# A change to a kernel

A Trainium2 kernel in raw Bass. Each change is traced through the code before it is run; then its result is given, and at the end why.

## The inputs

From the reference program:

~~~python
D_MODEL = 1024
BATCH = 1
SEQ = 512
DEPTH = 1
DEC_BATCH = 8
DEC_SEQ = 16
PAST_LEN = 512
CHUNK = 64
N_HEADS = 8
HEAD_DIM = 64
ATTN_WIDTH = N_HEADS * HEAD_DIM
CONV_WIDTH = 512
CONV_K = 3
Q_BLOCK = 128
N_GROUPS = 4
EXPERTS_PER_GROUP = 4
N_EXPERTS = N_GROUPS * EXPERTS_PER_GROUP
TOP_K = 2
D_EXPERT = 512
PLE_DIM = 256
EPS = 1e-6
IN_SIZES = (ATTN_WIDTH, ATTN_WIDTH, ATTN_WIDTH, CONV_WIDTH, CONV_WIDTH, CONV_WIDTH, D_MODEL, D_MODEL)
IN_TOTAL = sum(IN_SIZES)
kernel_name = "stickbreak_shortconv_hmoe_stream_step"
_drawn_inputs = setup_inputs
def setup_inputs(seed: int = 0) -> dict:
    key = jax.random.key(seed)
    ks = jax.random.split(key, 32)
    def nrm(k, shape, scale=1.0):
        return jax.random.normal(k, shape, jnp.float32) * scale
    L = DEPTH
    return {
        'x_prompt': nrm(ks[0], (BATCH, SEQ, D_MODEL)),
        'x_sample': nrm(ks[1], (DEC_BATCH, DEC_SEQ, D_MODEL)),
        'cache_k': nrm(ks[2], (L, DEC_BATCH, PAST_LEN, N_HEADS, HEAD_DIM)),
        'cache_v': nrm(ks[3], (L, DEC_BATCH, PAST_LEN, N_HEADS, HEAD_DIM)),
        'state_conv': nrm(ks[4], (L, DEC_BATCH, CONV_K - 1, CONV_WIDTH)),
        'p_prompt': nrm(ks[5], (L, BATCH, SEQ, PLE_DIM)),
        'p_sample': nrm(ks[6], (L, DEC_BATCH, DEC_SEQ, PLE_DIM)),
        'ln_mix': 1.0 + nrm(ks[7], (L, D_MODEL), 0.05),
        'w_in': nrm(ks[8], (L, D_MODEL, IN_TOTAL), D_MODEL ** -0.5),
        'q_norm': 1.0 + nrm(ks[9], (L, HEAD_DIM), 0.05),
        'k_norm': 1.0 + nrm(ks[10], (L, HEAD_DIM), 0.05),
        'conv_w': nrm(ks[11], (L, CONV_K, CONV_WIDTH), CONV_K ** -0.5),
        'w_attn_branch': nrm(ks[12], (L, ATTN_WIDTH, D_MODEL), ATTN_WIDTH ** -0.5),
        'w_conv_branch': nrm(ks[13], (L, CONV_WIDTH, D_MODEL), CONV_WIDTH ** -0.5),
        'w_out': nrm(ks[14], (L, D_MODEL, D_MODEL), D_MODEL ** -0.5),
        'ln_ffn': 1.0 + nrm(ks[15], (L, D_MODEL), 0.05),
        'w_router_group': nrm(ks[16], (L, D_MODEL, N_GROUPS), D_MODEL ** -0.5),
        'b_router_group': nrm(ks[17], (L, N_GROUPS), 0.01),
        'w_router_expert': nrm(ks[18], (L, D_MODEL, N_EXPERTS), D_MODEL ** -0.5),
        'b_router_expert': nrm(ks[19], (L, N_EXPERTS), 0.01),
        'w_exp_gate': nrm(ks[20], (L, N_EXPERTS, D_MODEL, D_EXPERT), D_MODEL ** -0.5),
        'w_exp_up': nrm(ks[21], (L, N_EXPERTS, D_MODEL, D_EXPERT), D_MODEL ** -0.5),
        'w_exp_down': nrm(ks[22], (L, N_EXPERTS, D_EXPERT, D_MODEL), D_EXPERT ** -0.5),
        'ln_ple': 1.0 + nrm(ks[23], (L, D_MODEL), 0.05),
        'w_ple_gate': nrm(ks[24], (L, D_MODEL, D_MODEL), D_MODEL ** -0.5),
        'w_ple_proj': nrm(ks[25], (L, PLE_DIM, D_MODEL), PLE_DIM ** -0.5),
    }
def setup_inputs(seed=0):
    import zlib
    import numpy as np
    out = dict(_drawn_inputs(seed))
    spreads = {}
    factors = {'q_norm': 4.24, 'b_router_group': 11.064, 'b_router_expert': 5.901, 'ln_ple': 7.294}
    for name, (base, spread) in spreads.items():
        noise = np.random.default_rng([zlib.crc32(name.encode()), seed]).standard_normal(out[name].shape)
        drawn = base * np.exp(spread * noise) if base else spread * noise
        out[name] = __import__('jax').numpy.asarray(drawn.astype(out[name].dtype))
    for name, factor in factors.items():
        out[name] = (out[name] * factor).astype(out[name].dtype)
    return out
~~~

## The kernel

This version passes the check below. Parts that the changes do not touch are left out, as marked.

~~~python
from contextlib import ExitStack
import numpy as np
import concourse.bass as bass
from concourse import mybir
F32, F32R, BF16, I32 = mybir.dt.float32, mybir.dt.float32r, mybir.dt.bfloat16, mybir.dt.int32
ACT, ALU, AX = mybir.ActivationFunctionType, mybir.AluOpType, mybir.AxisListType
P = 128
D = 1024
KD = D // P
TP, B, TS = 512, 8, 16
T = TP + B * TS
NT = T // P
W = 512
KW = W // P
H, HD = 8, 64
HP = H // 2
PAST = 512
KB = PAST // P
NG, EG = 4, 4
NE = NG * EG
FE = 512
PLE = 256
EPS = 1e-6
C = 128
OV_TILES = (T - C) // P
RING = 4
W_IN_COLS = [0, 1, 2, 4, 5, 3]
U_A, U_C, U_D, U_P, U_M, U_G = 0, 24, 48, 56, 58, 250
CH_A, CH_C, CH_D, CH_P, CH_G = 0, 6, 14, 16, 18
NSTREAM = 12
G_X, G_STATE, G_QK, G_CONV, G_PLE, G_R, G_F = 0, 10, 11, 21, 22, 27, 37
class Unit:
    def __init__(self, c, stride=0, k=0):
        self.c, self.stride, self.k, self.slot = c, stride, k, c % RING
    def plus(self, n):
        return Unit(self.c + n, self.stride, self.k)
    def count(self, less=0):
        return (self.c + 1 - less) + self.stride * self.k
    def turn16(self):
        return 16 * (self.c // RING + 1) + 16 * (self.stride // RING) * self.k
    def mm(self, less=0):
        return 5 * (self.c + 1 - less) + 5 * self.stride * self.k
def program(nc, I, O):
    ctx = ExitStack()
    with ctx:
        base = 16512
        cursor = [base]
        def at(name, shape, dt, off):
            return nc.alloc_sbuf_tensor_at(name, shape, dt, offset=off)
        def size(shape, dt=F32):
            n = 2 if dt == BF16 else 4
            for s in shape[1:]:
                n *= s
            return (n + 31) // 32 * 32
        def sb(name, shape, dt=F32):
            t = at(name, shape, dt, cursor[0])
            cursor[0] += size(shape, dt)
            return t
        class Region:
            def __init__(self, nbytes):
                self.start = cursor[0]
                self.end = self.start + nbytes
                cursor[0] += nbytes
            def lay(self, *specs):
                off, out = self.start, []
                for name, shape, dt in specs:
                    out.append(at(name, shape, dt, off))
                    off += size(shape, dt)
                assert off <= self.end, (specs, off, self.end)
                return out if len(out) > 1 else out[0]
# ... lines 71 to 73 left out
        before = sb("before", [P, P], BF16)
# ... lines 75 to 108 left out
        slotf = sb("slotf", [P, 4, 2, NT])
# ... lines 110 to 121 left out
        XR = Region(NT * D * 4)
        HT = Region(2 * KD * T * 4)
        CT = Region(2 * KW * T * 4)
        AT = Region(2 * KW * T * 4)
        QK = Region(2 * KW * T * 4)
        VV = Region(NT * W * 4)
        TAIL = Region(229344 - cursor[0])
# ... lines 129 to 138 left out
        up, us = TAIL.lay(("up", [P, KW, 2 + TP], F32), ("us", [P, KW, B, 2 + TS], F32))
# ... lines 140 to 162 left out
        NYG = 4
        yg = at("yg", [P, NYG, D], F32, VV.start)
        hn3, eo = QK.lay(("hn3", [P, 2, D], F32), ("eo", [P, 4, W], F32))
        bank = [ctx.enter_context(nc.psum_tensor(f"bank{i}", [P, 512], F32)) for i in range(8)]
        Xd = nc.dram_tensor("moe_rows", ((NE * C) + NE * OV_TILES * P, D), F32, kind="Internal").ap()
        Yd = nc.dram_tensor("moe_out", ((NE * C) + NE * OV_TILES * P, D), F32, kind="Internal").ap()
        def sem(name):
            return ctx.enter_context(nc.semaphore(name))
# ... lines 171 to 178 left out
        s_lo = sem("weights_lo")
# ... lines 180 to 254 left out
        s_o_pe = sem("overflow_products")
        s_o_act = sem("overflow_scalar")
        s_o_dve = sem("overflow_vector")
        s_o_st = sem("overflow_stored")
# ... lines 259 to 263 left out
        def load_unit(sp, u, src):
            if u.c >= RING:
                sp.wait_ge(s_lo, u.count(RING))
            sp.dma_start(raw[:, u.slot], src).then_inc(s_raw[u.slot], 16)
        def split_hi(act, u):
            act.wait_ge(s_raw[u.slot], u.turn16())
            if u.c >= RING:
                act.wait_ge(s_mm, u.mm(RING))
            nc.scalar.activation(whi[:, u.slot], raw[:, u.slot], ACT.Copy).then_inc(s_hi, 1)
        def split_lo(dve, u):
            dve.wait_ge(s_hi, u.count())
            nc.vector.tensor_tensor(out=wlo[:, u.slot], in0=raw[:, u.slot], in1=whi[:, u.slot].bitcast(F32),
                                    op=ALU.subtract).then_inc(s_lo, 1)
        def three(pe, out, a_hi, a_lo, b_hi, b_lo, first, last):
            pe.matmul(out, a_hi, b_hi, start=first, stop=False, skip_group_check=True)
            pe.matmul(out, a_lo, b_hi, start=False, stop=False, skip_group_check=True)
            return pe.matmul(out, a_hi, b_lo, start=False, stop=last, skip_group_check=True)
        def ring_bank(g):
            return bank[5 + g % 3]
        def rows(w, k0, col):
            return w[k0 * P:(k0 + 2) * P, col:col + W].rearrange("(k p) c -> p k c", p=P)
        def flat(name):
            return I[name].rearrange("o k n -> (o k) n")
        @block.sync
        def _(sp):
# ... lines 289 to 305 left out
            def cache(b, par, reuse):
                if reuse > 0:
                    sp.wait_ge(s_kt, 4 * b)
                sp.dma_start(kc[:, :, :], ck[:, bass.ds(b, 1)].rearrange("p o kb c -> p (o kb) c")).then_inc(s_kc, 16)
                if reuse > 1:
                    sp.wait_ge(s_avs, b - 1)
                sp.dma_start(vc[:, par], cv[:, bass.ds(b, 1)].rearrange("p o kb c -> p (o kb) c")).then_inc(s_vcl[par], 16)
                sp.dma_start(vn[:, par], vnew[bass.ds(b, 1)].rearrange("o s c -> s (o c)")).then_inc(s_vcl[par], 16)
# ... lines 314 to 350 left out
            dwn = I["w_exp_down"].rearrange("o e (k p) f -> p (o e) k f", p=P)
            def gate_up_src(e, j):
                return gup[j // 4][:, bass.ds(e, 1), 2 * (j % 4):2 * (j % 4) + 2].rearrange("p o k f -> p (o k) f")
            def down_src(e, j):
                return dwn[:, bass.ds(e, 1), 2 * (j % 2):2 * (j % 2) + 2,
                           (j // 2) * W:(j // 2 + 1) * W].rearrange("p o k f -> p (o k) f")
            for j in range(4):
                load_unit(sp, Unit(U_M + j), gate_up_src(0, j))
            sp.wait_ge(s_scat, 16 * 2 * NT)
            for e in range(2):
                sp.dma_start(xe[:, e], Xd[e * C:(e + 1) * C, :]).then_inc(s_xe[e], 16)
            for j in range(4, 8):
                load_unit(sp, Unit(U_M + j), gate_up_src(0, j))
            def expert_loads(e, par, rows_next=True):
                for j in range(4):
                    load_unit(sp, Unit(U_M - 4 + j, NSTREAM, e), gate_up_src(e, j))
                if rows_next:
                    sp.wait_ge(s_xt, 2 * e)
                    sp.dma_start(xe[:, 1 - par], Xd[bass.ds((e + 1) * C, C), :]).then_inc(s_xe[1 - par], 16)
                for j in range(4, 8):
                    load_unit(sp, Unit(U_M - 4 + j, NSTREAM, e), gate_up_src(e, j))
                for j in range(4):
                    load_unit(sp, Unit(U_M + 4 + j, NSTREAM, e), down_src(e - 1, j))
            with sp.Fori(0, NE // 2 - 1) as i:
                expert_loads(2 * i + 1, 1)
                expert_loads(2 * i + 2, 0)
            expert_loads(NE - 1, 1, rows_next=False)
            for j in range(4):
                load_unit(sp, Unit(U_G - 4 + j), down_src(NE - 1, j))
            sp.wait_ge(s_flag, 1)
            over = sp.value_load(flag[0:1, 0:1], min_val=0, max_val=1)
            with sp.If(over > 0):
                with sp.Fori(0, NE) as e:
                    with sp.Fori(0, OV_TILES) as o:
                        n = e * OV_TILES + o
                        sp.wait_ge(s_o_act, 3 * n + 3)
                        sp.dma_start(xe[:, 0], Xd[bass.ds(NE * C + n * P, P), :]).then_inc(s_o_x, 16)
                        for j in range(12):
                            if j >= RING:
                                sp.wait_ge(s_o_pe, 14 * n + j - 2)
                            sp.dma_start(raw[:, j % RING], gate_up_src(e, j) if j < 8 else down_src(e, j - 8)
                                         ).then_inc(s_o_raw[j % RING], 16)
            sp.dma_start(lnb[:, :], I["ln_ple"].to_broadcast([P, D])).then_inc(s_ln, 16)
            for i in range(8):
                load_unit(sp, Unit(U_G + i), rows(flat("w_ple_gate"), 2 * (i % 4), (i // 4) * W))
            for i in range(2 * NT):
                n, t = i // NT, i % NT
                dst = (O[0].rearrange("o (t p) d -> p (o t) d", p=P)[:, t] if t < NT - 1
                       else O[1].rearrange("b s d -> (b s) d"))
                sp.wait_ge(s_eo, i + 1)
                sp.dma_start(dst[:, n * W:(n + 1) * W], eo[:, i % 4]).then_inc(s_out[i % 4], 16)
            for i in range(4):
                sp.wait_ge(s_out[i], 16 * len(range(i, 2 * NT, 4)))
            sp.wait_ge(s_ko[0], 16 * 2)
            sp.wait_ge(s_ko[1], 16 * 3)
            sp.wait_ge(s_vout, 16 * NT)
            sp.wait_ge(s_ncvo, 32)
        @block.gpsimd
        def _(pool):
            pl_ = nc.gpsimd
            for tile, value in ((ident, 0.0), (um, -1.0), (neg, -1.0), (before, 1.0), (onesb, 1.0), (ones1, 1.0),
                                (mhalf, -0.5), (zero, 0.0)):
                pl_.memset(tile[:], value).then_inc(s_made, 1)
            pl_.memset(qbd[:], 0.0).then_inc(s_made, 1)
            pl_.iota(desc[:], pattern=[[-1, 4]], base=4, channel_multiplier=0,
                     allow_small_or_imprecise_dtypes=True).then_inc(s_made, 1)
            pl_.iota(eidx[:], pattern=[[1, NE]], base=0, channel_multiplier=0,
                     allow_small_or_imprecise_dtypes=True).then_inc(s_made, 1)
            pool.wait_ge(s_made, 11)
            pl_.affine_select(out=ident[:], in_=ident[:], compare_op=ALU.not_equal, fill=1.0, base=0,
                              pattern=[[-1, P]], channel_multiplier=1).then_inc(s_made, 1)
            pl_.affine_select(out=um[:], in_=um[:], compare_op=ALU.is_ge, fill=0.0, base=0,
                              pattern=[[-1, P]], channel_multiplier=1).then_inc(s_made, 1)
            pl_.affine_select(out=before[:], in_=before[:], compare_op=ALU.is_gt, fill=0.0, base=0,
                              pattern=[[1, P]], channel_multiplier=-1).then_inc(s_made, 1)
            with nc.allow_non_contiguous_dma(reason="small weights"):
                pool.dma_start(qkg[:, 0], I["q_norm"].to_broadcast([P, HD])).then_inc(s_const, 16)
                pool.dma_start(qkg[:, 1], I["k_norm"].to_broadcast([P, HD])).then_inc(s_const, 16)
            step = [0]
            def link(ins):
                step[0] += 1
                ins.then_inc(s_pc, 1)
                pool.wait_ge(s_pc, step[0])
            def row_rms(i):
                pool.wait_ge(s_sq, i + 1)
                link(pl_.tensor_scalar(rms[:, i:i + 1], ss[:, i:i + 1], 1.0 / D, EPS, ALU.mult, ALU.add))
                pl_.tensor_tensor(rr[:, i:i + 1], rms[:, i:i + 1], mhalf[:, 0:1], ALU.pow).then_inc(s_r, 1)
            for t in range(NT):
                row_rms(t)
            pool.wait_ge(s_const, 32)
            link(pl_.tensor_scalar(qkg[:, 0], qkg[:, 0], HD ** -0.5, 1.0, ALU.mult, ALU.mult))
            with nc.allow_non_contiguous_dma(reason="small weights"):
                for j in range(3):
# ... lines 444 to 455 left out
            def store_k(n):
                t = n - NT
                pool.wait_ge(s_qn2, n + 1)
                pool.dma_start(kp[:, t] if t < NT - 1 else ks, qn2[:, n % 2]).then_inc(s_ko[n % 2], 16)
            for n in range(2 * NT):
                pool.wait_ge(s_free, n + 1)
                if n:
                    pool.wait_ge(s_ssq, n)
                pl_.tensor_tensor(sqb[:, 0], zb[:, n % 2], zb[:, n % 2], ALU.mult).then_inc(s_qsq, 1)
                pool.wait_ge(s_ssq, n + 1)
                link(pl_.tensor_scalar(msq[:, n], ssq[:, n], 1.0 / HD, EPS, ALU.mult, ALU.add))
                pl_.tensor_tensor(rq[:, n], msq[:, n], mhalf[:, :], ALU.pow).then_inc(s_rq, 1)
                if n > NT:
# ... lines 469 to 473 left out
            with pool.Fori(0, NE) as e:
                pool.dma_start(Xd[bass.ds(e * C, C), :].rearrange("r (a b) -> r a b", b=P),
                               zero[:, None, :].to_broadcast([P, D // P, P])).then_inc(s_zero, 16)
            pool.wait_ge(s_free, 5 * 5)
            pl_.tensor_copy(cpk[:, :, 0:2], up[:, :, TP:TP + 2]).then_inc(s_cpk, 1)
# ... lines 479 to 497 left out
            def mask_softplus(b):
                pool.wait_ge(s_sps, 2 * b + 2)
                pl_.affine_select(out=spn[:], in_=spn[:], compare_op=ALU.is_gt, fill=0.0, base=0,
                                  pattern=[[0, H], [1, TS]], channel_multiplier=-1).then_inc(s_spn, 1)
            def mask_weights(b, par):
                pool.wait_ge(s_eas, 2 * b + 2)
                pl_.affine_select(out=an[:, par], in_=an[:, par], compare_op=ALU.is_gt, fill=0.0, base=0,
                                  pattern=[[0, H], [1, TS]], channel_multiplier=-1).then_inc(s_ams, 1)
# ... lines 506 to 517 left out
            with pool.If(over > 0):
                with pool.Fori(0, NE * OV_TILES) as o:
                    pool.dma_start(Xd[bass.ds(NE * C + o * P, P), :].rearrange("r (a b) -> r a b", b=P),
                                   zero[:, None, :].to_broadcast([P, D // P, P])).then_inc(s_zero, 16)
                pool.wait_ge(s_zero, 16 * (NE + NE * OV_TILES))
            pool.wait_ge(s_slot, 1)
            for t in range(NT):
                for k in range(2):
                    pool.indirect_dma_start(out=Xd[:, :], out_offset=bass.IndirectOffsetOnAxis(
                        ap=slot[:, k, t:t + 1], axis=0), in_=h2[:, t, :], in_offset=None).then_inc(s_scat, 16)
            def store_y(e, par):
                pool.wait_ge(s_y, 2 * e + 2)
                pool.dma_start(Yd[bass.ds(e * C, C), :], y[:, par]).then_inc(s_yo[par], 16)
# ... lines 531 to 533 left out
            with pool.If(over > 0):
                pl_.tensor_tensor(free_[0:1], ones1[0:1], ones1[0:1], ALU.add).then_inc(s_o_free, 1)
                with pool.Fori(0, NE * OV_TILES) as o:
                    pool.wait_ge(s_o_act, 3 * o + 6)
                    pool.dma_start(Yd[bass.ds(NE * C + o * P, P), :], y[:, 0]).then_inc(s_o_st, 16)
                    pool.wait_ge(s_o_st, 16 * o + 16)
                    pl_.tensor_tensor(free_[0:1], ones1[0:1], ones1[0:1], ALU.add).then_inc(s_o_free, 1)
            pool.wait_ge(s_yo[0], 16 * NE // 2)
            pool.wait_ge(s_yo[1], 16 * NE // 2)
            def gather(i, n_rows):
                if i >= 2 * NT:
                    return
                if i >= NYG:
                    pool.wait_ge(s_yu, i - NYG + 1)
                pool.indirect_dma_start(out=yg[:, i % NYG, :], out_offset=None, in_=Yd[0:n_rows, :],
                                        in_offset=bass.IndirectOffsetOnAxis(ap=slot[:, i % 2, i // 2:i // 2 + 1], axis=0)
                                        ).then_inc(s_yg[i % NYG], 16)
            def gather_all(n_rows):
                for i in range(NYG):
                    gather(i, n_rows)
                for t in range(NT):
                    gather(NYG + 2 * t, n_rows)
                    gather(NYG + 2 * t + 1, n_rows)
                    row_rms(2 * NT + t)
            at_step = step[0]
            with pool.If(over > 0):
                gather_all(NE * C + NE * OV_TILES * P)
            step[0] = at_step
            with pool.Else():
                gather_all(NE * C)
        @block.scalar
        def _(act):
            sc = nc.scalar
            hi = lambda u: split_hi(act, Unit(u))
            def square(i, out, wait_sem, value):
                act.wait_ge(wait_sem, value)
                if i % NT:
                    act.wait_ge(s_sq, i)
                sc.activation(out[:, :], x[:, i % NT], ACT.Square, accum_out=ss[:, i:i + 1]).then_inc(s_sq, 1)
# ... lines 573 to 576 left out
            def norm_hi(g, t, half):
                act.wait_ge(s_tr, g + 1)
                sc.activation(hh[:, 4 * half:4 * half + 4, t * P:(t + 1) * P],
                              ring_bank(g)[:, :].rearrange("p (k t) -> p k t", k=4), ACT.Copy).then_inc(s_trh, 1)
# ... lines 581 to 642 left out
            def keys_out(b):
                for kb in range(2):
                    act.wait_ge(s_kt, 4 * b + kb + 1)
                    act.wait_ge(s_zs, b)
                    sc.activation(ktc[:, kb], bank[kb][:, :].rearrange("p (h t) -> p h t", h=HP), ACT.Copy).then_inc(s_kta, 1)
            def logs(b, par):
                zs, zn = bank[4 + par][:, :], bank[6 + par][0:TS, 0:P]
                act.wait_ge(s_zs, b + 1)
                act.wait_ge(s_sps, 2 * b)
                sc.activation(tms[:], zs, ACT.Abs).then_inc(s_lns, 1)
                sc.activation(tmpn[:], zn, ACT.Abs).then_inc(s_lns, 1)
                act.wait_ge(s_lns, 6 * b + 2)
                sc.activation(tms[:], tms[:], ACT.Exp, scale=-1.0).then_inc(s_lns, 1)
                sc.activation(tmpn[:], tmpn[:], ACT.Exp, scale=-1.0).then_inc(s_lns, 1)
                act.wait_ge(s_lns, 6 * b + 4)
                sc.activation(tms[:], tms[:], ACT.Ln, bias=1.0).then_inc(s_lns, 1)
                sc.activation(tmpn[:], tmpn[:], ACT.Ln, bias=1.0).then_inc(s_lns, 1)
            def weights(b, par):
                act.wait_ge(s_accs, b + 1)
                act.wait_ge(s_avs, b)
                sc.activation(a_s[par][:], bank[4 + par][:, :], ACT.Exp).then_inc(s_eas, 1)
                sc.activation(an[:, par], bank[6 + par][0:TS, 0:P], ACT.Exp).then_inc(s_eas, 1)
# ... lines 665 to 723 left out
            def rows_hi(e):
                for half in range(2):
                    act.wait_ge(s_xt, 2 * e + half + 1)
                    sc.activation(xh[:, 4 * half:4 * half + 4], bank[4 + half][:, :].rearrange("p (k t) -> p k t", k=4),
                                  ACT.Copy).then_inc(s_xh, 1)
            def silu(e, last_gate_unit):
                act.wait_ge(s_mm, last_gate_unit.mm())
                act.wait_ge(s_hm, e)
                sc.activation(si[:, :], bank[0][:, :], ACT.Silu).then_inc(s_si, 1)
            def hidden_hi(e):
                act.wait_ge(s_ht, e + 1)
                sc.activation(mh[:, :, :], bank[6][:, :].rearrange("p (k t) -> p k t", k=4), ACT.Copy).then_inc(s_hth, 1)
            def out_rows(n, e, par, turn, unit):
                act.wait_ge(s_mm, unit.mm())
                act.wait_ge(s_yo[par], 16 * turn)
                sc.activation(y[:, par, n * W:(n + 1) * W], bank[2 + n][:, :], ACT.Copy).then_inc(s_y, 1)
# ... lines 740 to 745 left out
            rows_hi(1)
            def expert_scalar(e, par, turn, rows_next=True):
                u = lambda j: Unit(U_M - 4 + j, NSTREAM, e)
                for j in range(4, 8):
# ... lines 750 to 773 left out
            with act.If(over > 0):
                act.wait_ge(s_yo[0], 16 * NE // 2)
                act.wait_ge(s_hm, NE)
                sc.activation(si[:, 0:1], ss[:, 0:1], ACT.Copy).then_inc(s_o_act, 3)
                act.wait_ge(s_o_act, 3)
                with act.Fori(0, NE * OV_TILES) as o:
                    act.wait_ge(s_o_pe, 14 * o + 5)
                    sc.activation(si[:, :], bank[0][:, :], ACT.Silu).then_inc(s_o_act, 1)
                    act.wait_ge(s_o_free, o + 1)
                    for n in range(2):
                        act.wait_ge(s_o_pe, 14 * o + 12 + 2 * n)
                        sc.activation(y[:, 0, n * W:(n + 1) * W], bank[2 + n][:, :], ACT.Copy).then_inc(s_o_act, 1)
            for i in range(4):
                hi(U_G + i)
# ... lines 788 to 804 left out
        def _(dve):
            ve = nc.vector
            lo = lambda u: split_lo(dve, Unit(u))
            step = [0]
            def link(ins):
                step[0] += 1
                ins.then_inc(s_vc, 1)
                dve.wait_ge(s_vc, step[0])
            def tt(out, a, b, op):
                return ve.tensor_tensor(out=out, in0=a, in1=b, op=op)
            def norm_rows(i, out):
                dve.wait_ge(s_r, i + 1)
                return ve.scalar_tensor_tensor(out=out, in0=x[:, i % NT], scalar=rr[:, i:i + 1], in1=lnb[:, :],
                                               op0=ALU.mult, op1=ALU.mult)
            def norm_lo(g, t, half):
                dve.wait_ge(s_trh, trh(g))
                dst = (slice(4 * half, 4 * half + 4), slice(t * P, (t + 1) * P))
                tt(hl[:, dst[0], dst[1]], ring_bank(g)[:, :].rearrange("p (k t) -> p k t", k=4),
                   hh[:, dst[0], dst[1]].bitcast(F32), ALU.subtract).then_inc(s_trf, 1)
            def trh(g):
                return g + 1 if g < 10 else 10 + g - G_PLE + 1 if g < G_R else 15 + g - G_F + 1
# ... lines 826 to 841 left out
            def head_sums(n):
                dve.wait_ge(s_qsq, n + 1)
                ve.tensor_reduce(out=ssq[:, n], in_=sqb[:, 0].rearrange("p (h d) -> p h d", h=H), axis=AX.X,
                                 op=ALU.add).then_inc(s_ssq, 1)
                dve.wait_ge(s_rq, n + 1)
                if n:
                    dve.wait_ge(s_qn2, n)
                tt(qn1[:, 0].rearrange("p (h d) -> p h d", h=H), zb[:, n % 2].rearrange("p (h d) -> p h d", h=H),
                   rq[:, n, :, None].to_broadcast([P, H, HD]), ALU.mult).then_inc(s_qn1, 1)
            def head_normed(n):
                if n >= 2:
                    dve.wait_ge(s_tr, G_QK + n - 1)
                if n >= NT + 2:
                    dve.wait_ge(s_ko[n % 2], 16 * ((n - NT) // 2))
                dve.wait_ge(s_qn1, n + 1)
                tt(qn2[:, n % 2].rearrange("p (h d) -> p h d", h=H), qn1[:, 0].rearrange("p (h d) -> p h d", h=H),
                   qkg[:, n // NT, None, :].to_broadcast([P, H, HD]), ALU.mult).then_inc(s_qn2, 1)
            def qk_out(n):
                g = G_QK + n
                dve.wait_ge(s_tr, g + 1)
                dst = (qT if n < NT else kT)[:, :, (n % NT) * P:(n % NT + 1) * P]
                ve.tensor_copy(dst, ring_bank(g)[:, :].rearrange("p (j t) -> p j t", j=KW)).then_inc(s_trf, 1)
# ... lines 864 to 892 left out
            for j in range(NT):
                dve.wait_ge(s_mm, 5 * 20 if j >= 3 else 5 * 19 + j + 1)
                if j < KW:
                    tt(up[:, j, 2:2 + TP], bank[j][:, :], ccT[:, j, 0:TP], ALU.mult).then_inc(s_free, 1)
                else:
                    for jj in range(KW):
                        ins = tt(us[:, jj, :, 2:2 + TS], bank[4][:, jj * P:(jj + 1) * P].rearrange("p (b s) -> p b s", b=B),
                                 ccT[:, jj, TP:T].rearrange("p (b s) -> p b s", b=B), ALU.mult)
                    ins.then_inc(s_free, 1)
            lo(23)
# ... lines 903 to 905 left out
            def conv(j):
                outs = (yc[:, j, 0:TP], yc[:, j, TP:T].rearrange("p (b s) -> p b s", b=B))
                ins_ = (lambda s: up[:, j, s:s + TP], lambda s: us[:, j, :, s:s + TS])
                for s in range(3):
                    for n in range(2):
                        if s == 0:
                            ins = ve.tensor_scalar(outs[n], ins_[n](0), convw[:, 0, j:j + 1], None, ALU.mult)
                        else:
                            ins = ve.scalar_tensor_tensor(out=outs[n], in0=ins_[n](s), scalar=convw[:, s, j:j + 1],
                                                          in1=outs[n], op0=ALU.mult, op1=ALU.add)
                    link(ins)
            for j in range(KW):
                conv(j)
                if j < 3:
                    lo(24 + j)
            for j in range(NT):
                dve.wait_ge(s_mm, 5 * 24 if j >= 3 else 5 * 23 + j + 1)
                if j < KW:
                    tt(ccT[:, j, 0:TP], bank[j][:, :], yc[:, j, 0:TP], ALU.mult).then_inc(s_free, 1)
                else:
                    tt(ccT[:, :, TP:T], bank[4][:, :].rearrange("p (j t) -> p j t", j=KW), yc[:, :, TP:T],
                       ALU.mult).then_inc(s_free, 1)
            lo(27)
            for j in range(NT):
# ... lines 930 to 936 left out
            for h in range(H):
# ... lines 938 to 941 left out
                for i, width in enumerate((512, 512, 256)):
                    ve.scalar_tensor_tensor(out=out[:, 512 * i:512 * i + width], in0=zb3[i][:, 0:width], scalar=0.0,
                                            in1=tmp[:, 512 * i:512 * i + width], op0=ALU.max, op1=ALU.add
                                            ).then_inc(s_spr, 1)
                if h in (3, 5, 7):
# ... lines 947 to 953 left out
            def keys_out(b):
                for kb in (2, 3):
                    dve.wait_ge(s_kt, 4 * b + kb + 1)
                    dve.wait_ge(s_zs, b)
                    ve.tensor_copy(ktc[:, kb], bank[kb][:, :].rearrange("p (h t) -> p h t", h=HP)).then_inc(s_ktv, 1)
            def softplus(b, par):
                dve.wait_ge(s_lns, 6 * b + 6)
                dve.wait_ge(s_accs, b)
                for out, z, tmp in ((sps, bank[4 + par][:, :], tms), (spn, bank[6 + par][0:TS, 0:P], tmpn)):
                    ve.scalar_tensor_tensor(out=out[:], in0=z, scalar=0.0, in1=tmp[:], op0=ALU.max, op1=ALU.add
                                            ).then_inc(s_sps, 1)
            def keep(b, par):
                dve.wait_ge(s_avs, b + 1)
                o = bank[6 + par][:, P:2 * P].rearrange("p (h q) -> p h q", h=HP)
                ve.tensor_copy(af[0:HD, :, bass.ds(b * TS, TS)], o[0:HD, :, 0:TS]).then_inc(s_af, 1)
                ve.tensor_copy(af[HD:P, :, bass.ds(b * TS, TS)], o[HD:P, :, TS:]).then_inc(s_af, 1)
            def place(b, par, reuse):
                if reuse:
                    dve.wait_ge(s_zs, b - 1)
                q_b = qT[:, :, bass.ds(b * TS + TP, TS)]
                ve.tensor_copy(qbd[0:HD, par, :, 0:TS], q_b[0:HD]).then_inc(s_qb, 1)
                ve.tensor_copy(qbd[HD:P, par, :, TS:], q_b[HD:P]).then_inc(s_qb, 1)
                ve.tensor_copy(ktn[:, par], kT[:, :, bass.ds(b * TS + TP, TS)]).then_inc(s_qb, 1)
# ... lines 977 to 995 left out
            def merged_lo(k):
                dve.wait_ge(s_mh, k + 1)
                tt(hl[:, k], m[:, k], hh[:, k].bitcast(F32), ALU.subtract).then_inc(s_ml, 1)
            for n in range(2):
                for q, nu in enumerate((4, 2, 4, 2)):
# ... lines 1001 to 1004 left out
                    if q % 2:
                        dve.wait_ge(s_free, 5 * d)
                        for j in range(NT):
                            dve.wait_ge(s_mm, 5 * (u0 + nu) if j >= 3 else 5 * (u0 + nu - 1) + j + 1)
                            dst, row = (m, 4 * n) if q == 1 else (mt, 0)
                            if j < KW:
                                tt(dst[:, row + j, 0:TP], bank[j][:, :], sg[:, j, 0:TP], ALU.mult).then_inc(s_free, 1)
                            else:
                                tt(dst[:, row:row + KW, TP:T], bank[4][:, :].rearrange("p (j t) -> p j t", j=KW),
                                   sg[:, :, TP:T], ALU.mult).then_inc(s_free, 1)
                    if q == 3:
                        dve.wait_ge(s_free, 5 * d + 5)
                        for j in range(KW):
                            tt(m[:, 4 * n + j], m[:, 4 * n + j], mt[:, j], ALU.add).then_inc(s_m, 1)
                        dve.wait_ge(s_m, 4 * n + 4)
                    lo(u0 + nu + 3)
# ... lines 1021 to 1025 left out
            for n in range(2):
# ... lines 1027 to 1030 left out
                for t in range(NT):
                    dve.wait_ge(s_mm, 5 * (u0 + 3) + t + 1)
                    tt(x[:, t, n * W:(n + 1) * W], x[:, t, n * W:(n + 1) * W], bank[t][:, :], ALU.add).then_inc(s_free, 1)
                lo(u0 + 7)
                if n == 0:
# ... lines 1036 to 1040 left out
            def h2_out(t):
                for half in range(2):
                    g = G_R + 2 * t + half
                    dve.wait_ge(s_tr, g + 1)
                    ve.tensor_copy(h2T[:, 4 * half:4 * half + 4, t * P:(t + 1) * P],
                                   ring_bank(g)[:, :].rearrange("p (k t) -> p k t", k=4)).then_inc(s_trf, 1)
# ... lines 1047 to 1051 left out
            h2_out(NT - 1)
            def bc(a, n):
                return a[:, :, None].to_broadcast([P, NT, n])
            def top(logits, vmax, choice):
                link(ve.tensor_reduce(out=vmax[:], in_=logits, axis=AX.X, op=ALU.max))
                link(tt(cand[:], logits, bc(vmax, 4), ALU.is_ge))
                link(tt(cand[:], cand[:], desc[:, None, :].to_broadcast([P, NT, 4]), ALU.mult))
                link(ve.tensor_reduce(out=cm1[:], in_=cand[:], axis=AX.X, op=ALU.max))
                link(tt(choice, cand[:], bc(cm1, 4), ALU.is_equal))
            dve.wait_ge(s_rt, 1)
            link(tt(lg[:], bank[6][:, 0:NT * (NG + NE)].rearrange("p (t n) -> p t n", t=NT),
                    rbias[:, None, :].to_broadcast([P, NT, NG + NE]), ALU.add))
            top(lg[:, :, 0:NG], gmax, og[:])
            tt(gdiff[:], lg[:, :, 0:NG], bc(gmax, NG), ALU.subtract).then_inc(s_d, 1)
            link(tt(prod[:], lg[:, :, NG:].rearrange("p t (g j) -> p t j g", g=NG),
                    og[:, :, None, :].to_broadcast([P, NT, EG, NG]), ALU.mult))
            link(ve.tensor_reduce(out=lsel[:], in_=prod[:], axis=AX.X, op=ALU.add))
            top(lsel[:], v1, ok[:, 0])
            link(ve.scalar_tensor_tensor(out=lsel2[:], in0=ok[:, 0], scalar=-3.0e38, in1=lsel[:], op0=ALU.mult,
                                         op1=ALU.add))
            top(lsel2[:], v2, ok[:, 1])
            tt(vdiff[:], v2[:], v1[:], ALU.subtract).then_inc(s_d, 1)
            for k in range(2):
                ins = tt(Mk[:, k].rearrange("p t (g j) -> p t g j", g=NG), og[:, :, :, None].to_broadcast([P, NT, NG, EG]),
                         ok[:, k, :, None, :].to_broadcast([P, NT, NG, EG]), ALU.mult)
            link(ins)
            tt(Mb[:], Mk[:, 0], Mk[:, 1], ALU.add).then_inc(s_M, 1)
            dve.wait_ge(s_rx, 2)
            ve.tensor_reduce(out=gsum[:], in_=gexp[:], axis=AX.X, op=ALU.add)
            link(ve.tensor_scalar(vsum[:], vexp[:], 1.0, None, ALU.add))
            link(tt(gsum[:], gsum[:], vsum[:], ALU.mult))
            link(ve.reciprocal(gate[:, 0], gsum[:]))
            link(tt(gate[:, 1], gate[:, 0], vexp[:], ALU.mult))
            dve.wait_ge(s_rk, 1)
            link(ve.tensor_copy(rk[:], bank[6][:, P:P + NT * NE].rearrange("p (t e) -> p t e", t=NT)))
            for k in range(2):
                ins = tt(mr[:, k], Mk[:, k], rk[:], ALU.mult)
            link(ins)
            link(ve.tensor_reduce(out=slotf[:, 0], in_=mr[:], axis=AX.X, op=ALU.add))
            link(tt(mr[:].rearrange("p k t e -> p (k t) e"), Mk[:].rearrange("p k t e -> p (k t) e"),
                    eidx[:, None, :].to_broadcast([P, 2 * NT, NE]), ALU.mult))
            link(ve.tensor_reduce(out=slotf[:, 1], in_=mr[:], axis=AX.X, op=ALU.add))
            link(ve.tensor_scalar(slotf[:, 2], slotf[:, 0], float(C), None, ALU.is_ge))
            ve.tensor_reduce(out=ovm[:], in_=slotf[:, 2], axis=AX.XY, op=ALU.max).then_inc(s_ovm, 1)
            link(ve.tensor_scalar(slotf[:, 3], slotf[:, 1], float(T - 2 * C), float((NE - 1) * C), ALU.mult, ALU.add))
            link(tt(slotf[:, 3], slotf[:, 3], slotf[:, 2], ALU.mult))
            link(ve.scalar_tensor_tensor(out=slotf[:, 0], in0=slotf[:, 1], scalar=float(C), in1=slotf[:, 0],
                                         op0=ALU.mult, op1=ALU.add))
            tt(slot[:], slotf[:, 0], slotf[:, 3], ALU.add).then_inc(s_slot, 1)
            dve.wait_ge(s_ov, 1)
            ve.tensor_scalar(flag[0:1, 0:1], bank[7][0:1, 0:1], 1.0, None, ALU.min).then_inc(s_flag, 1)
            lo(60)
            lo(61)
            def rows_lo(e):
                for half in range(2):
                    dve.wait_ge(s_xh, 2 * e + half + 1)
                    tt(xl[:, 4 * half:4 * half + 4], bank[4 + half][:, :].rearrange("p (k t) -> p k t", k=4),
                       xh[:, 4 * half:4 * half + 4].bitcast(F32), ALU.subtract).then_inc(s_xl, 1)
            def hidden(e, last_up_unit):
                dve.wait_ge(s_mm, last_up_unit.mm())
                dve.wait_ge(s_si, e + 1)
                dve.wait_ge(s_ht, e)
                tt(hm[:, :], bank[1][:, :], si[:, :], ALU.mult).then_inc(s_hm, 1)
            def hidden_lo(e):
                dve.wait_ge(s_hth, e + 1)
                tt(ml[:, :, :], bank[6][:, :].rearrange("p (k t) -> p k t", k=4), mh[:, :, :].bitcast(F32),
                   ALU.subtract).then_inc(s_htl, 1)
            rows_lo(0)
            for j in range(4, 11):
                lo(U_M + j)
            hidden(0, Unit(U_M + 7))
            lo(U_M + 11)
            rows_lo(1)
            def expert_vector(e, rows_next=True):
                u = lambda j: Unit(U_M - 4 + j, NSTREAM, e)
                for j in range(4, 8):
                    split_lo(dve, u(j))
                hidden_lo(e - 1)
                for j in range(8, 11):
                    split_lo(dve, u(j))
                hidden(e, u(7))
                split_lo(dve, u(11))
                if rows_next:
                    rows_lo(e + 1)
                last = 16 if rows_next else 16
                for j in range(12, last):
                    split_lo(dve, u(j))
            with dve.Fori(1, NE - 1) as e:
                expert_vector(e)
            expert_vector(NE - 1, rows_next=False)
            hidden_lo(NE - 1)
            dve.wait_ge(s_flag, 1)
            over = dve.value_load(flag[0:1, 0:1], min_val=0, max_val=1)
            with dve.If(over > 0):
                ve.memset(cm1[:], 0.0).then_inc(s_o_dve, 3)
                with dve.Fori(0, NE * OV_TILES) as o:
                    dve.wait_ge(s_o_pe, 14 * o + 1)
                    for half in range(2):
                        ins = ve.tensor_copy(oxT[:, 4 * half:4 * half + 4],
                                             bank[4 + half][:, :].rearrange("p (k t) -> p k t", k=4))
                    ins.then_inc(s_o_dve, 1)
                    dve.wait_ge(s_o_pe, 14 * o + 9)
                    dve.wait_ge(s_o_act, 3 * o + 4)
                    tt(hm[:, :], bank[1][:, :], si[:, :], ALU.mult).then_inc(s_o_dve, 1)
                    dve.wait_ge(s_o_pe, 14 * o + 10)
                    ve.tensor_copy(omT[:, :, :], bank[6][:, :].rearrange("p (k t) -> p k t", k=4)).then_inc(s_o_dve, 1)
            for i in range(4):
                lo(U_G + i)
            dve.wait_ge(s_ln, 48)
            for t in range(NT):
                for k in range(2):
                    i = 2 * t + k
                    dve.wait_ge(s_yg[i % NYG], 16 * (i // NYG + 1))
                    dve.wait_ge(s_yu, i)
                    ve.scalar_tensor_tensor(out=x[:, t], in0=yg[:, i % NYG], scalar=gate[:, k, t:t + 1], in1=x[:, t],
                                            op0=ALU.mult, op1=ALU.add).then_inc(s_yu, 1)
                if t >= 2:
                    dve.wait_ge(s_tr, G_F + 2 * (t - 2) + 2)
                norm_rows(2 * NT + t, hn3[:, t % 2]).then_inc(s_hn, 1)
                if t:
                    for half in range(2):
                        norm_lo(G_F + 2 * (t - 1) + half, t - 1, half)
            for half in range(2):
                norm_lo(G_F + 2 * (NT - 1) + half, NT - 1, half)
            for n in range(2):
                if n == 0:
                    for i in range(4, 7):
                        lo(U_G + i)
                for t in range(NT):
                    i = n * NT + t
                    cols = slice(n * W, (n + 1) * W)
                    dve.wait_ge(s_free, 5 * CH_G + i + 1)
                    link(tt(eo[:, i % 4], eo[:, i % 4], pp[:, t, cols], ALU.mult))
                    tt(eo[:, i % 4], eo[:, i % 4], x[:, t, cols], ALU.add).then_inc(s_eo, 1)
                if n == 0:
                    lo(U_G + 7)
        @block.tensor
        def _(pe):
            def tr(g, pairs):
                if g >= 3:
                    pe.wait_ge(s_trf, g - 2)
                for out, src, idn in pairs:
                    ins = pe.transpose(out, src, idn)
                ins.then_inc(s_tr, 1)
            def tr_rows(g, src, n=4):
                tr(g, [(ring_bank(g)[:, q * P:(q + 1) * P], src[:, q * P:(q + 1) * P], ident[:, :]) for q in range(n)])
            def natural(u0, nu, d, a_hi, a_lo, before_unit=None, before_tile=None, free=True):
                for i in range(nu):
                    u = Unit(u0 + i)
# ... lines 1201 to 1234 left out
            def x_rows(t):
                pe.wait_ge(s_hn, t + 1)
                for half in range(2):
                    tr_rows(G_X + 2 * t + half, hn[:, t % 2, half * W:(half + 1) * W])
            pe.wait_ge(s_made, 14)
            x_rows(0)
            def q_tile(i, t):
                if i == 0:
                    if t + 1 < NT:
                        x_rows(t + 1)
                    pe.wait_ge(s_trf, 2 * t + 2)
# ... lines 1246 to 1249 left out
            def qk_rows(first):
                def before(i, t):
                    if t == 0 and i >= 2:
                        for n in ((0, 1), (2, 3))[i - 2]:
                            pe.wait_ge(s_qn2, first + n + 1)
                            tr_rows(G_QK + first + n, qn2[:, (first + n) % 2])
                return before
            def qk_last(first):
                pe.wait_ge(s_qn2, first + NT)
                tr_rows(G_QK + first + NT - 1, qn2[:, (first + NT - 1) % 2])
# ... lines 1260 to 1270 left out
            def zreg(h, i, skip=0):
                bk, o = region[i]
                return bank[3 * (h % 2) + bk][:, o + skip:o + width[i]]
            def scores(h):
                r = HD * (h % 2)
                if h >= 2:
                    pe.wait_ge(s_ea, 3 * (h - 1))
                for i in (0, 1, 3, 2):
                    ins = pe.matmul(zreg(h, i), kT[r:r + HD, h // 2, i * P:(i + 1) * P],
                                    qT[r:r + HD, h // 2, i * P:TP], start=i != 3, stop=False, skip_group_check=True)
                ins.then_inc(s_z, 1)
            def log_sums(h):
                t = sp1280[h % 2]
                pe.wait_ge(s_sp, 4 * h + 4)
                for i in range(4):
                    ins = pe.matmul(zreg(h, i), um[:, :], t[:, off[i]:off[i] + width[i]], start=False, stop=False,
                                    skip_group_check=True)
                    for later in range(i + 1, 4):
                        ins = pe.matmul(zreg(h, i, (later - i) * P), neg[:, :], t[:, off[later]:off[later] + width[later]],
                                        start=False, stop=later == 3, skip_group_check=True)
                ins.then_inc(s_acc, 1)
            def values(h):
                r, pair = HD * (h % 2), h // 2
                pe.wait_ge(s_am, 4 * h + 4)
                if pair >= 2:
                    pe.wait_ge(s_al, pair - 1)
                for i in range(4):
                    ins = pe.matmul(bank[6 + pair % 2][r:r + HD, i * P:TP], v[:, i, h * HD:(h + 1) * HD],
                                    a1280[h % 2][:, off[i]:off[i] + width[i]], start=i == 0, stop=i == 3,
                                    skip_group_check=True)
                ins.then_inc(s_av, 1)
# ... lines 1302 to 1333 left out
            def sums_values(b, par, turn):
# ... lines 1335 to 1337 left out
                for kb in range(1, KB):
                    pe.matmul(z[:, 0:kb * P], neg[:, :], sps[:, None, kb * P:(kb + 1) * P].to_broadcast([P, kb, P]),
                              start=False, stop=False, skip_group_check=True)
                pe.matmul(z[:, :], neg[0:TS, :], spn[:, None, :].to_broadcast([TS, KB, P]), start=False, stop=True,
                          skip_group_check=True)
                pe.matmul(bank[6 + par][0:TS, 0:P], um[0:TS, 0:TS], spn[:, :], start=False, stop=True,
# ... lines 1344 to 1397 left out
            def expert_rows(e, par, turn):
                pe.wait_ge(s_xe[par], 16 * turn + 16)
                for half in range(2):
                    if not (isinstance(e, int) and e == 0):
                        pe.wait_ge(s_xl, 2 * e - 1 + half)
                    for q in range(4):
                        ins = pe.transpose(bank[4 + half][:, q * P:(q + 1) * P],
                                           xe[:, par, (4 * half + q) * P:(4 * half + q + 1) * P], ident[:, :])
                    ins.then_inc(s_xt, 1)
            def product(u, out, a_hi, a_lo, k0, first, last):
                pe.wait_ge(s_lo, u.count())
                for kk in range(2):
                    ins = three(pe, out, a_hi[:, k0 + kk], a_lo[:, k0 + kk], whi[:, u.slot, kk], wlo[:, u.slot, kk],
                                first and kk == 0, last and kk == 1)
                ins.then_inc(s_mm, 5)
            def gate_or_up(u, e, which):
                if which == 0:
                    pe.wait_ge(s_xl, 2 * e + 2)
                    pe.wait_ge(s_si, e)
                else:
                    pe.wait_ge(s_hm, e)
                for i in range(4):
                    product(u.plus(i), bank[which][:, :], xh, xl, 2 * i, i == 0, i == 3)
            def hidden_rows(e):
                pe.wait_ge(s_hm, e + 1)
                pe.wait_ge(s_htl, e)
                for q in range(4):
                    ins = pe.transpose(bank[6][:, q * P:(q + 1) * P], hm[:, q * P:(q + 1) * P], ident[:, :])
                ins.then_inc(s_ht, 1)
            def down(u, e):
                pe.wait_ge(s_htl, e + 1)
                for n in range(2):
                    pe.wait_ge(s_y, 2 * e)
                    for i in range(2):
                        product(u.plus(2 * n + i), bank[2 + n][:, :], mh, ml, 2 * i, i == 0, i == 1)
# ... lines 1433 to 1436 left out
            expert_rows(1, 1, 0)
            def expert(e, par, turn, rows_next=True):
                u = Unit(U_M - 4, NSTREAM, e)
                gate_or_up(u, e, 0)
                hidden_rows(e - 1)
                gate_or_up(u.plus(4), e, 1)
                if rows_next:
                    expert_rows(e + 1, 1 - par, turn)
                down(u.plus(8), e - 1)
# ... lines 1446 to 1453 left out
            with pe.If(over > 0):
                with pe.Fori(0, NE * OV_TILES) as o:
                    pe.wait_ge(s_o_dve, 3 * o + 3)
                    pe.wait_ge(s_o_act, 3 * o + 3)
                    pe.wait_ge(s_o_x, 16 * o + 16)
                    for k in range(KD):
# ... lines 1460 to 1477 left out
            def rows3(t):
                pe.wait_ge(s_hn, 2 * NT + t + 1)
                for half in range(2):
                    tr_rows(G_F + 2 * t + half, hn3[:, t % 2, half * W:(half + 1) * W])
            def g_tile(i, t):
                if i == 0:
                    if t == 0:
                        rows3(0)
                    if t + 1 < NT:
                        rows3(t + 1)
                    pe.wait_ge(s_trf, G_F + 2 * t + 2)
            natural(U_G, 4, CH_G, hh, hl, before_tile=g_tile)
            natural(U_G + 4, 4, CH_G + 1, hh, hl)
def kernel(**inputs):
# ... lines 1492 to 1494 left out
    arrays, I = {}, {}
    for name, a in inputs.items():
        a = np.ascontiguousarray(a)
        arrays["in_" + name] = a
        I[name] = nc.dram_tensor("in_" + name, a.shape, mybir.dt.from_np(a.dtype), kind="ExternalInput").ap()
    shapes = [(1, TP, D), (B, TS, D), (1, 1, TP, H, HD), (1, 1, TP, H, HD), (1, 1, 2, W),
              (1, B, TS, H, HD), (1, B, TS, H, HD), (1, B, 2, W)]
    O = [nc.dram_tensor(f"out_{i}", s, F32, kind="ExternalOutput").ap() for i, s in enumerate(shapes)]
# ... lines 1503 to 1506 left out
~~~

## The check

Each version is built for the chip and then run in the instruction-level simulator with its race detector on. The run must end, and the outputs must be finite and agree with the reference within bounds. A version can fail by a data race, a semaphore race, a deadlock, NaN or inf, wrong values, a read of memory that it has not written, or a refusal by the build. The simulator fills memory that was never written with NaN and refuses most reads of bytes that still belong to an earlier tile.

## Change 1, to the kernel above

~~~diff
--- before.py
+++ after.py
@@ -1091,9 +1091,9 @@
             link(tt(mr[:].rearrange("p k t e -> p (k t) e"), Mk[:].rearrange("p k t e -> p (k t) e"),
                     eidx[:, None, :].to_broadcast([P, 2 * NT, NE]), ALU.mult))
             link(ve.tensor_reduce(out=slotf[:, 1], in_=mr[:], axis=AX.X, op=ALU.add))
-            link(ve.tensor_scalar(slotf[:, 2], slotf[:, 0], float(C), None, ALU.is_ge))
+            link(ve.tensor_scalar(slotf[:, 2], slotf[:, 0], 64.0, None, ALU.is_ge))
             ve.tensor_reduce(out=ovm[:], in_=slotf[:, 2], axis=AX.XY, op=ALU.max).then_inc(s_ovm, 1)
-            link(ve.tensor_scalar(slotf[:, 3], slotf[:, 1], float(T - 2 * C), float((NE - 1) * C), ALU.mult, ALU.add))
+            link(ve.tensor_scalar(slotf[:, 3], slotf[:, 1], float(T - 2 * C), float(NE * C - 64), ALU.mult, ALU.add))
             link(tt(slotf[:, 3], slotf[:, 3], slotf[:, 2], ALU.mult))
             link(ve.scalar_tensor_tensor(out=slotf[:, 0], in0=slotf[:, 1], scalar=float(C), in1=slotf[:, 0],
                                          op0=ALU.mult, op1=ALU.add))
~~~

### Trace

1. The diff, in order.
 - Hunk line 1: the threshold in `slotf[:, 2]` falls from `float(C)` = 128 to 64.0.
 - Hunk line 2: the second scalar in `slotf[:, 3]` goes from (NE-1)*C = 1920 to NE*C - 64 = 1984.
 - Both feed `slot` (scatter and gather rows in `Xd`/`Yd`); the first also feeds `ovm`, hence `flag`. Shapes, semaphores and banks stay as they were.

2. Slot arithmetic: T = 640, C = 128, NE = 16, OV_TILES = 4, so T - 2C = 384.
 - For e = 3, rank 63: 384 + 63 = 447, in the main area.
 - For rank 64: 384 + 64 + (3*384 + 1984) = 3584 = 2048 + 3*512, the first row of expert 3's overflow area.
 - For e = 15, rank 64: 1920 + 64 + 5760 + 1984 = 9728 = 2048 + 15*512.
 - The mapping is NE*C + 512e + (rank - 64). An area of 512 rows holds ranks up to 575. With 1280 assignments averaging 80 per expert, passing that is not expected. All values are small integers, exact in fp32.

3. Operands: an fp32 immediate replaces another in the same VectorE instruction, so legality is unaffected. Main rows 64..127 of each expert hold zeros from the `zero` DMAs, giving finite outputs nobody gathers.

4. Does the flag change? 1280 assignments over 16 experts force some expert to at least 80, so some rank reaches 64 and `flag` is 1 on any input. With threshold 128 and a mean of 80 under small biases, the branch was probably idle before. Every `If(over > 0)` body now executes and needs tracing.

5. Entry to the branch. ScalarE waits `s_yo[0]` >= 128 and `s_hm` >= 16, then adds 3 to `s_o_act`. VectorE adds 3 to `s_o_dve`. SP at n = 0 waits `s_o_act` >= 3. The main stores depend on no branch body but Pool's zeroing one, which waits only for its own `zero` DMAs, so entry cannot block. `Xd` overflow rows are zeroed and waited for, 16*(16 + 64), before scatter.

6. Trips. The waits printed imply 14 PE increments per tile: 1 for row transposes, 8 gate/up, 1 hidden transpose, 4 down. The PE body is partly left out.
 - n = 0: j = 4 waits `s_o_pe` >= 2, unit 0 consumed; j = 11 waits >= 9, unit 7 consumed. ScalarE copies at 12 and 14.
 - n = 1: SP waits `s_o_act` >= 6, which needs the copy after PE count 14. Units 8..11 of tile 0 are finished before `raw` slots 0..3 are reloaded.
 - n = 63: the last SP wait is `s_o_pe` >= 14*63 + 9 = 891. Units 8..11 are then in flight; their products give 893..896.
 - `s_o_free` is o + 1 before y is rewritten, and the store is awaited. Banks 0..6 are guarded by `s_o_dve` and `s_o_act` 3o + 3.

7. What protects `raw` on leaving the SP loop? Next come the `lnb` load, which waits on nothing, and `load_unit(sp, Unit(U_G + i), ...)`. U_G = 250: the slot is 250 % 4 = 2, and the only wait is `s_lo` >= 250 + 1 - 4 = 247. VectorE already performed the splits through unit 249 before its branch, so `s_lo` has 250. For U_G+1..U_G+3 the waits are 248, 249, 250, also met. Only from U_G+4 on is a new split needed.

8. Hence SP issues four loads into slots 2, 3, 0, 1 immediately after issuing units 8..11 of tile 63 into slots 0..3. Is there another wait? No wait on `s_o_pe` 896, `s_o_act` or `s_o_raw` stands between on SP. `whi`/`wlo` are not involved: neither ScalarE nor VectorE has a split in its overflow body, so the products take weights from `raw`, as the `s_o_pe` guards on its reload show.

9. Consequence: the `w_ple_gate` load into slot 2 has no order against the PE read of unit 10, nor against the DMA that writes unit 10. The Trainium skill's DMA page says the same queue does not order two DMAs' writes; only the completion semaphore does. Down products also wait for gate, up, SiLU and hidden transposes, so the overwrite may well win.

10. Remaining places. Gather picks the `NE*C + NE*OV_TILES*P` = 10240 row form; `step[0]` is reset so either branch has the same `s_pc` counts. All overflow stores are awaited before gathers. These hold.

11. Weighing: the addressing is right, but the change makes the overflow branch certain, and its exit leaves `raw` unguarded on every run. Wrong values would only follow from that overlap, so the race is met first. The forecast is a data race on `raw` between the U_G loads and the last overflow tile's down weights.

Verdict before the run: it fails with a data race (chance of passing: 13 in 100).

### Result

The version failed with a data race.

~~~text
RaceCondition: Single-core race (core 0)
WRITE(raw_104) without proper synchronization with prior op WRITE(raw_104) that updates overflow_raw_loaded2 to 3072, but this WRITE only waited on overflow_raw_loaded2 >= 3056. Both are SDMA packets (numbered per (queue, engine) ring, over the whole run, in the order their producers registered them): prior is packets on HWDGE queue of SP (qSPDynamicHW) engines 0,1,2,3,4,5,6,7,8,9,10,11,12,13,14,15 (#1135 on engine 0); current is packets on HWDGE queue of SP (qSPDynamicHW) engines 0,1,2,3,4,5,6,7,8,9,10,11,12,13,14,15 (#1138 on engine 0): same ring (engine 0), but no packet from #1135 up to (n [cut]
Prior Instruction I-686 :  SP DMACopy out=[dt.float32@raw_104_set+2048:[[4096, 128], [512, 2], [1, 512]], R64[SP_bcreg0_lo:SP_bcreg0_hi]] in=[dt.float32@in_w_exp_down_set:R[SP_tmp_684][[1024, 128], [131072, 2], [1, 512]], R64[SP_bcreg0_lo:SP_bcreg0_hi]] queue=qSPDynamicHW mode=Copy oob_is_err=True cce_op=AluOpType.bypass single_packet=False ant_dge_precooked=True  update:S[overflow_raw_loaded2]+=16
Current Instruction I-703 :  SP DMACopy wait:S[weights_lo]>=247 out=[dt.float32@raw_104_set+2048:[[4096, 128], [512, 2], [1, 512]]] in=[dt.float32@in_w_ple_gate_set:[[1024, 128], [131072, 2], [1, 512]]] queue=qSPDynamicHW mode=Copy oob_is_err=True cce_op=AluOpType.bypass single_packet=False ant_dge_precooked=True  update:S[raw_loaded2]+=16
~~~

## Trying a fix

Steps 7 to 9 found this. I-703 is the `w_ple_gate` load, with its `weights_lo` wait of 247; I-686 is tile 63's j = 10 load. Slot 2 gets three loads per tile: 16*3*64 = 3072, against the 3056 waited on. The message is cut in its ring comparison.

~~~diff
--- before.py
+++ after.py
@@ -391,4 +391,5 @@
                             sp.dma_start(raw[:, j % RING], gate_up_src(e, j) if j < 8 else down_src(e, j - 8)
                                          ).then_inc(s_o_raw[j % RING], 16)
+                sp.wait_ge(s_o_pe, 14 * NE * OV_TILES)
             sp.dma_start(lnb[:, :], I["ln_ple"].to_broadcast([P, D])).then_inc(s_ln, 16)
             for i in range(8):
~~~

Count 896 = 14*64 comes only after tile 63's last down product, so all four `raw` slots are written and read before SP moves on. PE needs no later SP load to reach it. The total is taken from the waits at 14*o + 12 and 14*o + 14, likely right with the PE body partly hidden. A second fault at the exit on another engine is the remaining risk; ScalarE's splits wait for the new loads, and the gathers wait for every overflow store. Chance of passing: 86 in 100.

The patched version passed the check.

The pass confirms that `s_o_pe` reaches 896 and that the wait orders the U_G loads; the patched version was not run on a chip. The total of 14 per tile rests on printed waits, the PE body being partly left out. The patch cures the fault and keeps the change. It gives up the overlap of the last tile with the U_G loads and with the `lnb` load, which did not need holding back.

## Why change 1 failed

Within one ring a write after an earlier write is not ordered, and nothing is ordered across engines. The Trainium skill's DMA page gives the remedy: the issuing engine waits for completion before it issues the dependent DMA.

Unchanged lines are to blame: the passing kernel was protected by the branch most likely staying idle at 128. A chip could lose unit 10 or multiply the wrong weights (not run).

The trace in hindsight. The forecast was right, by the right cause. Steps 7 to 9 decided it, and they hold.

Steps 6 and 8 went beyond printed lines: step 6 took the 14 increments per tile from waits, the PE body being partly left out, and step 8 inferred from the guards that products read `raw`. Step 4's "probably idle before" was a guess; the message's 3072 shows that SP issued the loads of all 64 tiles after the change, and the earlier pass fits an idle branch. The PE read of unit 10 is not named by the message. The trace named no second fault, and the patched version passed without showing one.

To carry over. When a changed threshold makes a rarely taken branch run, check what each queue still has in flight as it leaves the branch, and whether a wait, on that branch's own counters or on one that implies them, orders the next loads into those buffers after it.
